# A change to a kernel

A Trainium2 kernel in Tile. Each change is traced through the code before it is run; then its result is given, and at the end why.

## The inputs

From the reference program:

~~~python
D_MODEL = 2048
BATCH = 1
SEQ = 256
DEPTH = 2
MLSTM_HEADS = 4
MLSTM_V_DIM = D_MODEL // (2 * MLSTM_HEADS)
MLSTM_QK_DIM = MLSTM_V_DIM // 2
MLSTM_CHUNK = 64
CONV_WIDTH = 4
HEAD_DIM = 64
ATTN_HEADS = D_MODEL // (2 * HEAD_DIM)
KV_HEADS = 4
WINDOW = 128
ATTN_BLOCK = WINDOW
D_FF = 4 * D_MODEL
NORM_EPS = 1e-6
N_MOD = 6
MLSTM_QK_W = MLSTM_HEADS * MLSTM_QK_DIM
MLSTM_V_W = MLSTM_HEADS * MLSTM_V_DIM
ATTN_Q_W = ATTN_HEADS * HEAD_DIM
ATTN_KV_W = KV_HEADS * HEAD_DIM
D_MIX = MLSTM_V_W + ATTN_Q_W
IN_SIZES = (MLSTM_QK_W, MLSTM_QK_W, MLSTM_V_W, MLSTM_V_W, MLSTM_HEADS, MLSTM_HEADS, ATTN_Q_W, ATTN_KV_W, ATTN_KV_W)
D_IN = sum(IN_SIZES)
kernel_name = 'hymba_mlstm_swa_sink_alibi_sandwich_adaln'
_drawn_inputs = setup_inputs
def setup_inputs(seed: int = 0) -> dict:
    key = jax.random.key(seed)
    ks = jax.random.split(key, 24)
    nrm = jax.random.normal
    L = DEPTH
    def gain(k, shape):
        return 1.0 + 0.05 * nrm(k, shape, jnp.float32)
    return {
        'x': nrm(ks[0], (BATCH, SEQ, D_MODEL), jnp.float32),
        'c': nrm(ks[1], (BATCH, D_MODEL), jnp.float32),
        'w_ada': 0.5 * D_MODEL ** -0.5 * nrm(ks[2], (L, D_MODEL, N_MOD * D_MODEL), jnp.float32),
        'b_ada': 0.02 * nrm(ks[3], (L, N_MOD * D_MODEL), jnp.float32),
        'g_pre_mix': gain(ks[4], (L, D_MODEL)),
        'g_post_mix': gain(ks[5], (L, D_MODEL)),
        'g_pre_mlp': gain(ks[6], (L, D_MODEL)),
        'g_post_mlp': gain(ks[7], (L, D_MODEL)),
        'w_in': D_MODEL ** -0.5 * nrm(ks[8], (L, D_MODEL, D_IN), jnp.float32),
        'conv_w': CONV_WIDTH ** -0.5 * nrm(ks[9], (L, CONV_WIDTH, 2 * MLSTM_QK_W), jnp.float32),
        'conv_b': 0.02 * nrm(ks[10], (L, 2 * MLSTM_QK_W), jnp.float32),
        'b_i': 0.1 * nrm(ks[11], (L, MLSTM_HEADS), jnp.float32),
        'b_f': jnp.linspace(3.0, 6.0, MLSTM_HEADS, dtype=jnp.float32)[None, :] + 0.1 * nrm(ks[12], (L, MLSTM_HEADS), jnp.float32),
        'g_mlstm_head': gain(ks[13], (L, MLSTM_HEADS, MLSTM_V_DIM)),
        'g_attn_out': gain(ks[14], (L, ATTN_Q_W)),
        'attn_sinks': 0.5 * nrm(ks[15], (L, ATTN_HEADS), jnp.float32),
        'w_out': D_MIX ** -0.5 * nrm(ks[16], (L, D_MIX, D_MODEL), jnp.float32),
        'w_up': D_MODEL ** -0.5 * nrm(ks[17], (L, D_MODEL, D_FF), jnp.float32),
        'w_down': D_FF ** -0.5 * nrm(ks[18], (L, D_FF, D_MODEL), jnp.float32),
    }
def setup_inputs(seed=0):
    import zlib
    import numpy as np
    out = dict(_drawn_inputs(seed))
    spreads = {}
    factors = {'g_post_mlp': 2.854,
     'conv_b': 8.0,
     'b_i': 64.0,
     'g_mlstm_head': 21.615,
     'g_attn_out': 11.638,
     'g_post_mix': 2.751,
     'attn_sinks': 3.57}
    for name, (base, spread) in spreads.items():
        noise = np.random.default_rng([zlib.crc32(name.encode()), seed]).standard_normal(out[name].shape)
        drawn = base * np.exp(spread * noise) if base else spread * noise
        out[name] = jnp.asarray(drawn.astype(out[name].dtype))
    for name, factor in factors.items():
        out[name] = (out[name] * factor).astype(out[name].dtype)
    return out
~~~

## The kernel

This version passes the check below. Parts that the changes do not touch are left out, as marked.

~~~python
from contextlib import ExitStack, nullcontext
import concourse.bass as bass
import concourse.tile as tile
from concourse import mybir
from concourse._compat import with_exitstack
F32 = mybir.dt.float32
F32R = mybir.dt.float32r
BF16 = mybir.dt.bfloat16
I32 = mybir.dt.int32
AF = mybir.ActivationFunctionType
ALU = mybir.AluOpType
AX = mybir.AxisListType
PSUM = bass.MemoryType.PSUM
P = 128
D = 2048
KT = D // P
S = 256
DEPTH = 2
EPS = 1e-6
NH = 4
DK = 128
DV = 256
BIG = 1e30
NL = 234
O_GPM, O_GPL, O_CW, O_CB, O_GM, O_GA, O_SK, O_BI = 0, 16, 32, 64, 72, 80, 88, 104
O_BA, O_GQM, O_GQL = 106, 202, 218
NCOL = DEPTH * NL
K_ID, K_DIST, K_CAUS = 0, 128, 512
NCONST = 640
@with_exitstack
def hymba_kernel(ctx: ExitStack, tc: tile.TileContext, x_d, c_d, cols_d, cons_d, wada_d,
                 wst_d, wsu_d, win_d, wg_d, wout_d, wup_d, wdn_d, out_d):
    nc = tc.nc
    G = nc.gpsimd
    strict = {"on": False, "last": {}}
    class Engine:
        def __init__(self, engine):
            self.engine = engine
# ... lines 39 to 43 left out
            def pinned(*args, **kw):
                if not strict["on"]:
                    with tc.issue_after(last):
                        return make(*args, **kw)
                made = tc.keep_in_program_order(make(*args, **kw))
                strict["last"][self] = made.ins
                return made
            return pinned
    V, A, T = Engine(nc.vector), Engine(nc.scalar), Engine(nc.tensor)
    def pool(name, bufs=1, **kw):
        return ctx.enter_context(tc.tile_pool(name=name, bufs=bufs, **kw))
# ... lines 55 to 63 left out
    smp = pool("small", bufs=4)
# ... lines 65 to 68 left out
    x = xp.tile([P, 2, D], F32, name="x")
    cols = cp.tile([P, NCOL], F32, name="cols")
    cons = cp.tile([P, NCONST], F32, name="cons")
    cact = cp.tile([P, D], F32, name="cact")
    zrow = cp.tile([4, P], F32, name="zrow")
    orow = cp.tile([4, P], F32, name="orow")
# ... lines 75 to 77 left out
    eps = cp.tile([P, 1], F32, name="eps")
# ... lines 79 to 81 left out
    YW = 2 * (DV + 1)
    CH = [slice(c * 512, (c + 1) * 512) for c in range(4)]
    TK = [slice(0, P), slice(P, S)]
    def ytile(name):
        return yp.tile([P, YW], F32, tag="y", name=name)[:, 0:512]
    def both_parts(name):
        return htp.tile([P, 4, 2, S], F32R, tag="ht", name=name)
    def square_sum(src, acc, name, **kw):
        jk = jkp.tile([P, 512], BF16, tag="jk", name=name)
        return A.activation(jk[:, :src.shape[-1]], src, AF.Square, accum_out=acc, **kw).ins
    def lcol(l, off, n):
        base = l * NL + off
        return cols[:, base:base + n]
    hold = {"hi": None, "lo": None, "ada": None}
    def rsqrt(ssq, n_over, n, name):
        v, y, t = [smp.tile([P, n], F32, tag=f"rs_{a}", name=f"{name}_{a}") for a in "vyt"]
        V.tensor_scalar(v, ssq, 1.0 / n_over, EPS, ALU.mult, ALU.add)
        V.tensor_scalar(y.bitcast(I32), v.bitcast(I32), -0.5, 1597463007.0, ALU.mult, ALU.add)
        V.tensor_scalar(v, v, -0.5, None, ALU.mult)
        for _ in range(3):
            V.tensor_tensor(t, y, y, ALU.mult)
            V.tensor_tensor(t, t, v, ALU.mult)
            last = V.scalar_tensor_tensor(y, t, 1.5, y, ALU.add, ALU.mult)
        hold["ada"] = last.ins
        return y
    def rsqrt_one(ssq, n_over, name):
        h, y, t = [smp.tile([P, 1], F32, tag=f"rs_{a}", name=f"{name}_{a}") for a in "vyt"]
        A.activation(y, ssq, AF.Sqrt, bias=eps, scale=1.0 / n_over)
        V.tensor_scalar(h, ssq, -0.5 / n_over, -0.5 * EPS, ALU.mult, ALU.add)
        V.reciprocal(y, y)
        V.tensor_scalar(t, y, y, h, ALU.mult, ALU.mult)
        V.scalar_tensor_tensor(y, t, 1.5, y, ALU.add, ALU.mult)
        return y
    SHA, SCA, GTA, SHM, SCM, GTM = range(6)
    plan = []
    def halves(kind, l, u, src):
        return [("w", [((kind, l, u), 8 * i)], src[i]) for i in range(2)]
    def ada_items(l, vs, j0=0, j1=KT // 2):
        return [("a", l, v, jp) for jp in range(j0, j1) for v in vs]
    def weave(ws, *segments):
        at = {}
        for ads, start, upto in segments:
            for k, a in enumerate(ads):
                at.setdefault(start + int(k * (upto - start) / len(ads)), []).append(a)
        for n, w in enumerate(ws):
            plan.append(w)
            plan.extend(at.pop(n, []))
        assert not at
    UV0, UKV, UQ0, UQ1, UQM, UKM, UV1, UO0, UO1 = range(9)
    FIRST = (UV0, UKV, UQ0, UQ1)
    NUP = (4, 2)
    LAST = (0, 1, 2, 3)
# ... lines 134 to 174 left out
    LA, RING, AHEAD = 2, 4, 5
    raws, splits, elsewhere = {}, {}, {}
    st = {"load": 0, "split": 0, "mm": 0, "ahead": LA + 1}
    modc = [colp.tile([P, 6, KT], F32, name=f"modc{l}") for l in range(DEPTH)]
    modn = {}
    def load_to(n):
        while st["load"] <= min(n, len(loads) - 1):
            k = st["load"]
            raw = rawp.tile([P, 2048], F32, tag="raw", name=f"raw{k}")
            nc.sync.dma_start(raw, loads[k])
            raws[k] = raw
            st["load"] += 1
    def behind(what):
        return tc.issue_after(hold[what]) if hold[what] is not None else nullcontext()
# ... lines 189 to 206 left out
    def ada_until(l, *vs, n=KT):
        while any(modn.get((l, v), 0) < n for v in vs):
            ada_op()
    def split_hi():
        s = st["split"]
        n, unit, kt, k0 = subs[s]
        while ada_fifo and ada_fifo[0][0] < n - 3:
            ada_op()
        load_to(n + AHEAD)
        raw = raws[n][:, k0 * 512:(k0 + 2) * 512].rearrange("p (a b) -> p a b", a=2)
        if s in elsewhere:
            hi, lo = elsewhere.pop(s)()
        else:
            hi = hip.tile([P, 2, 512], F32R, tag="whi", name=f"whi{s}")
            lo = lop.tile([P, 2, 512], F32R, tag="wlo", name=f"wlo{s}")
        with behind("hi"):
            A.activation(hi, raw, AF.Copy)
        splits[s] = (unit, kt, hi, lo, raw)
    def split_lo():
        s = st["split"]
        n = subs[s][0]
        unit, kt, hi, lo, raw = splits[s]
        if ada_fifo and ada_fifo[0][0] < n:
            ada_op()
        with behind("lo"):
            V.tensor_tensor(lo, raw, hi.bitcast(F32), ALU.subtract)
        splits[s] = (unit, kt, hi, lo)
        st["split"] += 1
    def split():
        split_hi()
        split_lo()
    def split_to(n):
        while st["split"] < min(n, len(subs)):
            split()
    def prefill(n=LA):
        split_to(st["mm"] + n)
    def take():
        s = st["mm"]
        st["mm"] += 1
        return splits.pop(s)
    class Task:
        def __init__(self, gen):
            self.gen, self.done = gen, False
            tasks.append(self)
        def advance(self):
            try:
                next(self.gen)
            except StopIteration:
                self.done = True
                tasks.remove(self)
        def finish(self):
            n = 0
            while not self.done:
                n += 1
                assert n < 500
                self.advance()
                if n > 3:
                    side()
    tasks = []
    live = {"x": 0, "w": 0, "t": 0, "q": 0}
    def side():
        for t in list(tasks):
            if not t.done:
                t.advance()
    def xalloc(name):
        live["x"] += 1
        assert live["x"] <= 4, name
        return ps_x.tile([P, 512], F32, tag="x", name=name)
    def xdone(n=1):
        live["x"] -= n
    class Unit:
        def __init__(self, name, unit, nk, act, body, spare=False, banks=2):
            self.unit, self.nk, self.act, self.body, self.spare = unit, nk, act, body, spare
            self.started = [False] * banks
            if spare:
                self.ps = [xalloc(f"{name}_{b}") for b in range(banks)]
            else:
                self.ps = [ps_mm.tile([P, 512], F32, tag="mm", name=f"{name}_{b}") for b in range(banks)]
        def mm(self, slab, **kw):
            unit, kt0, hi, lo = slab
            assert unit == self.unit, (unit, self.unit)
            for k in range(2):
                xh, xl = self.act(kt0 + k)
                self.body(self, xh, xl, hi[:, k, :], lo[:, k, :], kt0 + k, **kw)
        def slabs(self, n):
            for _ in range(n):
                prefill(st["ahead"])
                side()
                self.mm(take())
        def slabs_by_token(self):
            prefill(RING)
            four = [take() for _ in range(4)]
            for tok in range(2):
                for s in four:
                    if tok == 0:
                        side()
                    self.mm(s, toks=(tok,))
        def run(self, deep=0):
            self.slabs(self.nk // 2 - deep)
            for _ in range(deep):
                st["ahead"] += 1
                self.slabs(1)
            st["ahead"] = LA + 1
            return self.ps
        def products(self, o, b, pairs, kt):
            last = kt == self.nk - 1
            for i, (a, w) in enumerate(pairs):
                T.matmul(o, a, w, start=not self.started[b], stop=last and i == 2, skip_group_check=True)
                self.started[b] = True
    def body_xs(u, xh, xl, wh, wl, kt, toks=(0, 1)):
        for tok in toks:
            h, l_ = xh[:, TK[tok]], xl[:, TK[tok]]
            pairs = ((h, wh), (l_, wh), (h, wl)) if len(toks) > 1 else ((h, wh), (h, wl), (l_, wh))
            u.products(u.ps[tok], tok, pairs, kt)
    def body_ws(u, xh, xl, wh, wl, kt):
        for j in range(4):
            cs = slice(j * P, (j + 1) * P)
            u.products(u.ps[j // 2][:, (j % 2) * S:(j % 2) * S + S], j // 2,
                       ((wh[:, cs], xh), (wh[:, cs], xl), (wl[:, cs], xh)), kt)
    ONES = [(j, w) for j in range(4) for w in (1, 0)]
    TWOS = [(j + k, w) for j in (0, 2) for w in (1, 0) for k in range(2)]
    def body_wide(u, xh, xl, wh, wl, kt):
        for j, wide in ONES if kt % 8 else TWOS:
            cs = slice(j * P, (j + 1) * P)
            if wide:
                T.matmul(u.ps[j], wh[:, cs], u.act.both(kt), start=kt == 0, stop=False, skip_group_check=True)
            else:
                T.matmul(u.ps[j][:, 0:S], wl[:, cs], xh, start=False, stop=kt == u.nk - 1, skip_group_check=True)
    def body_mix(u, xh, xl, wh, wl, kt):
        for j in range(2):
            cs = slice(j * P, (j + 1) * P)
            u.products(u.ps[0][:, j * S:j * S + S], 0, ((wh[:, cs], xh), (wh[:, cs], xl), (wl[:, cs], xh)), kt)
        for tok in range(2):
            h, l_ = xh[:, TK[tok]], xl[:, TK[tok]]
            u.products(u.ps[1][:, tok * S:tok * S + S], 1,
                       ((h, wh[:, 256:512]), (l_, wh[:, 256:512]), (h, wl[:, 256:512])), kt)
    def pair(b):
        return b.rearrange("p (j t) -> p j t", j=2)
    gps = {}
    def gate_rows(l, v):
        while modn.get((l, v), 0) < KT or live["x"] > 3:
            yield
        ps = xalloc(f"psg{l}_{v}")
        T.transpose(ps[0:KT, 0:P], modc[l][:, v, :], ident)
        row = smp.tile([P, 4, P], F32, tag="hf", bufs=2, name=f"grow{l}_{v}")[0:KT, 0, :]
        V.tensor_copy(row, ps[0:KT, 0:P])
        xdone()
        dr = drp.tile([KT, P], F32, tag="gdr", name=f"gdr{l}_{v}")
        nc.sync.dma_start(dr, row)
        gp = gpp.tile([P, D], F32, tag="gp", name=f"gp{l}_{v}")
        nc.sync.dma_start(gp, dr.rearrange("a b -> (a b)").partition_broadcast(P))
        gps[l, v] = gp
    class PreNorm:
        def __init__(self, tag, l, vsc, vsh, yg=None, ssy=None):
            self.tag, self.l, self.vsc, self.vsh, self.yg, self.ssy = tag, l, vsc, vsh, yg, ssy
            self.xn, self.groups, self.r, self.sums = {}, {}, {}, {}
        def gain(self, tok):
            tot = smp.tile([P, 1], F32, tag="ssq1", name=f"sst{self.tag}_{tok}")
            V.tensor_reduce(tot, self.ssy[:, tok, :], AX.X, ALU.add)
            return rsqrt_one(tot, D, f"rp{self.tag}_{tok}")
        def sums_of(self, tok):
            if tok not in self.sums:
                self.sums[tok] = smp.tile([P, 3, 4], F32, tag="sums", name=f"sums{self.tag}_{tok}")
            return self.sums[tok]
        def old(self, tok, c):
            square_sum(x[:, tok, CH[c]], self.sums_of(tok)[:, 0, c:c + 1], f"jkx{self.tag}_{tok}_{c}")
        def branch(self, tok, c, waste):
            q, y = self.sums_of(tok), self.yg[c][tok]
            V.scalar_tensor_tensor(waste, y, 2.0, x[:, tok, CH[c]], ALU.mult, ALU.mult, accum_out=q[:, 1, c:c + 1])
            square_sum(y, q[:, 2, c:c + 1], f"jkb{self.tag}_{tok}_{c}")
        def step(self, c, tok, r, store=False):
            xc = x[:, tok, CH[c]]
            V.scalar_tensor_tensor(xc, self.yg[c][tok], r, xc, ALU.mult, ALU.add)
            if store:
                nc.sync.dma_start(out_d[tok, :, CH[c]], xc)
        def squares(self, tok):
            return smp.tile([P, 4], F32, tag="ssq4", name=f"sq{self.tag}_{tok}")
        def root(self, tok, sq):
            ssq = smp.tile([P, 1], F32, tag="ssq1", name=f"ssq{self.tag}_{tok}")
            V.tensor_reduce(ssq, sq, AX.X, ALU.add)
            self.r[tok] = rsqrt_one(ssq, D, f"rn{self.tag}_{tok}")
        def root_after(self, tok, r):
            q = smp.tile([P, 3], F32, tag="sums3", name=f"sum3{self.tag}_{tok}")
            v = smp.tile([P, 1], F32, tag="ssq1", name=f"ssq{self.tag}_{tok}")
            V.tensor_reduce(q, self.sums[tok], AX.X, ALU.add)
            V.tensor_scalar(v, q[:, 2:3], r, q[:, 1:2], ALU.mult, ALU.add)
            V.scalar_tensor_tensor(v, v, r, q[:, 0:1], ALU.mult, ALU.add)
            V.tensor_scalar(v, v, 0.0, 1.0 / D, ALU.max, ALU.mult)
            self.r[tok] = rsqrt_one(v, 1, f"rn{self.tag}_{tok}")
        def scale(self, tok, chunks, by=(1, 3)):
            for c in chunks:
                o = self.xn[c, tok] = ytile(f"xn{self.tag}_{c}_{tok}")
                if c in by:
                    A.activation(o, x[:, tok, CH[c]], AF.Copy, scale=self.r[tok])
                else:
                    V.tensor_scalar(o, x[:, tok, CH[c]], self.r[tok], None, ALU.mult)
        def norm(self, tok):
            sq = self.squares(tok)
            for c in range(4):
                square_sum(x[:, tok, CH[c]], sq[:, c:c + 1], f"jk{self.tag}_{tok}_{c}")
            self.root(tok, sq)
            self.scale(tok, range(4))
        def group(self, g, tok):
            hh, hl, mods, hf = self.begin(g, tok)
            ps = xalloc(f"pst{self.tag}_{g}_{tok}")
            for k in range(4):
                T.transpose(ps[:, k * P:(k + 1) * P], self.xn[g, tok][:, k * P:(k + 1) * P], ident)
            def scaled(ks):
                for k in ks:
                    A.activation(hf[:, k, :], ps[:, k * P:(k + 1) * P], AF.Identity, bias=mods[k][1], scale=mods[k][0])
                if 3 in ks:
                    xdone()
            return (lambda: scaled((0, 1)), lambda: scaled((2, 3)), lambda: A.activation(hh, hf, AF.Copy),
                    lambda: V.tensor_tensor(hl, hf, hh.bitcast(F32), ALU.subtract))
        def whole_group(self, g, tok):
            for f in self.group(g, tok):
                f()
        def group_fast(self, g, tok, between):
            hh, hl, mods, hf = self.begin(g, tok)
            ps = [xalloc(f"pst{self.tag}_{g}_{tok}_{i}") for i in range(2)]
            pk = [ps[k // 2][:, (k % 2) * P:(k % 2 + 1) * P] for k in range(4)]
            for k in range(4):
                T.transpose(pk[k], self.xn[g, tok][:, k * P:(k + 1) * P], ident)
            for k, (gc, sc) in enumerate(mods):
                A.activation(hh[:, k, :], pk[k], AF.Identity, bias=sc, scale=gc)
            between()
            for i in range(2):
                kk = slice(2 * i, 2 * i + 2)
                for k in range(2 * i, 2 * i + 2):
                    V.tensor_scalar(hf[:, k, :], pk[k], mods[k][0], mods[k][1], ALU.mult, ALU.add)
                V.tensor_tensor(hl[:, kk, :], hf[:, kk, :], hh[:, kk, :].bitcast(F32), ALU.subtract)
            xdone(2)
        def begin(self, g, tok):
            tag, l = self.tag, self.l
            ada_until(l, self.vsc, self.vsh, n=4 * g + 4)
            if g not in self.groups:
                self.groups[g] = both_parts(f"ht{tag}_{g}")
            hh, hl = [self.groups[g][:, :, a, TK[tok]] for a in range(2)]
            mods = [[modc[l][:, v, kt:kt + 1] for v in (self.vsc, self.vsh)] for kt in range(4 * g, 4 * g + 4)]
            return hh, hl, mods, smp.tile([P, 4, P], F32, tag="hf", bufs=2, name=f"hf{tag}_{g}_{tok}")
        def turn_in(self, xnT, tok, g0=0):
            for g in range(g0, 4):
                ps = xalloc(f"pst{self.tag}_{g}_{tok}")
                for k in range(4):
                    T.transpose(ps[:, k * P:(k + 1) * P], self.xn[g, tok][:, k * P:(k + 1) * P], ident)
                o = xnT[g][:, :, TK[tok]]
                p4 = ps.rearrange("p (k t) -> p k t", k=4)
                if g % 2:
                    A.activation(o, p4, AF.Copy)
                else:
                    V.tensor_copy(o, p4)
                xdone()
        def modulate(self, e, xnT, hfp):
            tag, l, g = self.tag, self.l, e // 2
            ada_until(l, self.vsc, self.vsh, n=2 * e + 2)
            if g not in self.groups:
                self.groups[g] = both_parts(f"ht{tag}_{g}")
            hh, hl = [self.groups[g][:, 2 * (e % 2):2 * (e % 2) + 2, a, :] for a in range(2)]
            hf = hfp.tile([P, 2, S], F32, tag="r", name=f"hfs{tag}_{e}")
            for k in range(2):
                kt = 2 * e + k
                src = xnT[g][:, kt % 4, :]
                gc, sc = [modc[l][:, v, kt:kt + 1] for v in (self.vsc, self.vsh)]
                if k % 2:
                    A.activation(hf[:, k, :], src, AF.Identity, bias=sc, scale=gc)
                else:
                    V.tensor_scalar(hf[:, k, :], src, gc, sc, ALU.mult, ALU.add)
            A.activation(hh, hf, AF.Copy)
            V.tensor_tensor(hl, hf, hh.bitcast(F32), ALU.subtract)
        def __call__(self, kt):
            t = self.groups[kt // 4][:, kt % 4]
            return t[:, 0, :], t[:, 1, :]
        def both(self, kt):
            return self.groups[kt // 4][:, kt % 4].rearrange("p a t -> p (a t)")
    def in_ht(t):
        v = t.rearrange("p (a k) b s -> p a k (b s)", a=2)
        return v[:, 0], v[:, 1]
    def in_s(tiles):
        return [t.rearrange("p (k b) s -> p k (b s)", k=2) for t in tiles]
    def spread(s0, places, later):
        for i, t in enumerate(places):
            elsewhere[s0 + 1 + i] = lambda t=t: t
        for i, f in enumerate(later):
            elsewhere[s0 + 8 + i] = f
    def turn(units, evac, early, nrm, make, staged=None):
        s0 = st["mm"]
        units[0].slabs(1)
        split_to(s0 + 7)
        rest = []
        for i, u in enumerate(units[1:]):
            if early is not None and i == 3:
                early(0)
            side()
            rest.append((u, take()))
            u.mm(rest[-1][1], toks=(0,))
            split_to(s0 + 8 + (early is not None))
        strict["on"] = True
        for u, slab in rest[:6]:
            u.mm(slab, toks=(1,))
        ahead = st["split"] > s0 + 8
        evac(0)
        r = nrm.gain(0)
        if not ahead:
            split_hi()
        nrm.root_after(0, r)
        nrm.step(0, 0, r)
        nrm.scale(0, (0,), ())
        nrm.step(1, 0, r)
        nrm.scale(0, (1,), ())
        steps = nrm.group(0, 0)
        units[-1].mm(rest[6][1], toks=(1,))
        for f in steps[:3]:
            f()
        nrm.step(2, 0, r)
        if not ahead:
            split_lo()
        split_hi()
        if early is not None:
            early(1)
        steps[3]()
        nrm.step(3, 0, r)
        split_lo()
        evac(1)
        steps = nrm.group(1, 0)
        unit = make[0]()
        four = [take() for _ in range(2)]
        for slab in four:
            unit.mm(slab, toks=(0,))
        r = nrm.gain(1)
        steps[0]()
        nrm.root_after(1, r)
        steps[1]()
        steps[2]()
        nrm.step(0, 1, r)
        nrm.scale(1, (0,), ())
        nrm.step(1, 1, r)
        nrm.scale(1, (1,), ())
        split_hi()
        steps[3]()
        def between():
            split_lo()
            nrm.step(2, 1, r)
        nrm.group_fast(0, 1, between)
        four.append(take())
        unit.mm(four[2], toks=(0,))
        steps = nrm.group(1, 1)
        unit.mm(four[0], toks=(1,))
        unit.mm(four[1], toks=(1,))
        split_hi()
        for f in steps:
            f()
        split_lo()
        nrm.step(3, 1, r)
        four.append(take())
        unit.mm(four[3], toks=(0,))
        for slab in four[2:]:
            unit.mm(slab, toks=(1,))
        units = [unit]
        strict["on"] = False
        hold["hi"], hold["lo"], hold["ada"] = [strict["last"][e] for e in (A, V, V)]
        for tok in range(2):
            nrm.scale(tok, range(2, 4))
        if staged:
            order, wide, small, done = staged
            xnT = {g: wide.tile([P, 4, S], F32, tag="sl", name=f"xnT{nrm.tag}_{g}") for g in (2, 3)}
            for tok in range(2):
                nrm.turn_in(xnT, tok, 2)
            strict["last"].clear()
            for m in make[1:]:
                units.append(m())
                units[-1].slabs(4)
            for e in range(4, 8):
                nrm.modulate(e, xnT, small)
                for u in order:
                    units[u].slabs(1)
                    if e == 7 and u < 3:
                        done(u, units[u])
            return units
        for g in (2, 3):
            for tok in range(2):
                nrm.whole_group(g, tok)
        strict["last"].clear()
        for m in make[1:]:
            units.append(m())
            units[-1].slabs(4)
        return units
    crow = gpp.tile([P, D], F32, tag="gp", name="crow")[0:1, :]
    nc.sync.dma_start(crow, c_d)
    nc.sync.dma_start(cols, cols_d)
    nc.sync.dma_start(cons, cons_d)
    for tok in range(2):
        nc.sync.dma_start(x[:, tok, :], x_d[tok])
    for c in range(4):
        ps = xalloc(f"psc{c}")
        T.matmul(ps, orow[0:1, :], crow[:, CH[c]], start=True, stop=True)
        sg = ytile(f"sgc{c}")
        A.activation(sg, ps, AF.Sigmoid)
        V.tensor_tensor(cact[:, CH[c]], ps, sg, ALU.mult)
        xdone()
    hT = PreNorm("a0", 0, SCA, SHA)
    starts = []
    for l in range(DEPTH):
        L = str(l)
        def unit(u, body, nm, spare=False):
            return Unit(f"{nm}{L}", ("in", l, u), KT, hT, body, spare)
        if l == 0:
            with tc.tile_pool(name="start", bufs=1) as stp, tc.tile_pool(name="start2", bufs=2) as stp2:
                xnT = [stp.tile([P, 4, S], F32, name=f"xnT{g}") for g in range(4)]
# ... lines 615 to 617 left out
                first = [unit(UV0, body_xs, "vm0"), unit(UKV, body_mix, "kva"),
                         unit(UQ0, body_ws, "qa0", True), unit(UQ1, body_ws, "qa1", True)]
                for e in range(8):
                    hT.modulate(e, xnT, stp2)
# ... lines 622 to 625 left out
        qkp = mix.enter_context(tc.tile_pool(name="qk" + L, bufs=3))
        vp = mix.enter_context(tc.tile_pool(name="v" + L, bufs=1))
        tp = mix.enter_context(tc.tile_pool(name="tmp" + L, bufs=2))
        fl = {}
        def walloc(name, count=1):
            live["w"] += count
            assert live["w"] <= 7, name
            return tp.tile([P, 384], F32, tag="w", bufs=7, name=name)
        def talloc(name):
            live["t"] += 1
            assert live["t"] <= 3, name
            return tp.tile([P, 2, S], F32, tag="t2k", bufs=3, name=name)
        ha = {}
        kaT = vp.tile([P, 2, S], F32, name=f"kaT{L}")
        vat = vp.tile([P, 2, S], F32, name=f"vat{L}")
        ssa = smp.tile([P, 2, 4], F32, tag="ssa", name=f"ssa{L}")
        mx, nm, sm, es = [vp.tile([P, 16, 2], F32, name=f"{n}{L}") for n in ("mx", "nm", "sm", "es")]
        sk = lcol(l, O_SK, 16)
        def evac_kv(ps):
            A.activation(kaT, pair(ps[0]), AF.Copy)
            A.activation(vat, pair(ps[1]), AF.Copy)
            fl["kv"] = True
            yield
        def evac_qa(un, u):
            live["q"] += 1
            qa = qkp.tile([P, 4, S], F32, tag="qk", name=f"qa{L}_{u}")
            for b in range(2):
                A.activation(qa[:, 2 * b:2 * b + 2, :], pair(un.ps[b]), AF.Copy, scale=0.125)
            if un.spare:
                xdone(2)
            fl["qa", u] = qa
            yield
        def by_group(t, u, i):
            return t.rearrange("p (u a i b) c -> p u i a b c", u=2, a=2, i=2, b=2)[:, u, i]
        def swa_pair(h, po):
            u, j, heads = h // 8, h % 4, (h, h + 4)
            live["w"] += 2
            pss = [xalloc(f"pss{L}_{g}") for g in heads]
            for c0, c1, tok, keys in ((0, P, 0, TK[0]), (P, 3 * P, 1, slice(0, S))):
                for a in range(2):
                    rows = slice(64 * a, 64 * a + 64)
                    T.matmul(pss[a][:, c0:c1], fl["qa", u][rows, j, TK[tok]], kaT[rows, u, keys],
                             start=True, stop=True)
            yield
            s = [walloc(f"s{L}_{g}", 0) for g in heads]
            for a, g in enumerate(heads):
                V.scalar_tensor_tensor(s[a], dist, -(2.0 ** (-8.0 * (g + 1) / 16.0)), pss[a][:, 0:384],
                                       ALU.mult, ALU.add)
                xdone()
                V.tensor_reduce(mx[:, g, 0:1], s[a][:, 0:P], AX.X, ALU.max)
                V.tensor_reduce(mx[:, g, 1:2], s[a][:, P:384], AX.X, ALU.max)
# ... lines 677 to 683 left out
            for a, g in enumerate(heads):
                while live["x"] > 3:
                    yield
                pt = xalloc(f"pt{L}_{g}")
                for b in range(3):
                    T.transpose(pt[:, b * P:(b + 1) * P], s[a][:, b * P:(b + 1) * P], ident)
                yield
                sT = walloc(f"sT{L}_{g}", 0)
                A.activation(sT, pt[:, 0:384], AF.Copy)
                xdone()
                yield
                vs = slice((g // 4) * 64, (g // 4) * 64 + 64)
                c0 = (2 * a + h % 2) * 64
                o0, o1 = po[:, c0:c0 + 64], po[:, 256 + c0:256 + c0 + 64]
                T.matmul(o0, sT[:, 0:P], vat[:, 0, vs], start=True, stop=True)
                T.matmul(o1, sT[:, P:2 * P], vat[:, 0, vs], start=True, stop=False)
                T.matmul(o1, sT[:, 2 * P:3 * P], vat[:, 1, vs], start=False, stop=True)
                live["w"] -= 1
        def swa_out(g, po):
# ... lines 703 to 712 left out
            for b in range(2):
# ... lines 714 to 717 left out
                V.tensor_tensor(o.rearrange("p a (h d) -> p a h d", h=2),
                                po[:, b * 256:b * 256 + 256].rearrange("p (a h d) -> p a h d", a=2, h=2),
                                smg[:, :, :, b].unsqueeze(3).broadcast_to([P, 2, 2, 64]), ALU.mult)
            xdone()
            yield
            for b in range(2):
                jk = jkp.tile([P, 512], BF16, tag="jk", name=f"jka{L}_{g}_{b}")
# ... lines 725 to 727 left out
        def swa():
            while ("qa", 0) not in fl or "kv" not in fl:
                yield
            pairs = [8 * u + 2 * i + b for u in range(2) for i in range(2) for b in range(2)]
            fly, nxt, outs, po = [], 0, [], None
            while nxt < 8 or fly or outs:
                for f in list(fly):
                    try:
                        next(f[0])
                    except StopIteration:
                        fly.remove(f)
                        live["q"] -= f[1] % 4 == 3
                        if f[1] % 2:
                            outs.append(swa_out(f[1] // 2, f[2]))
                            po = None
                for o in list(outs):
                    try:
# ... lines 745 to 758 left out
            sst = smp.tile([P, 2], F32, tag="ssq2", name=f"ssat{L}")
# ... lines 760 to 767 left out
        def conv_silu(ps, u, out_scale):
# ... lines 769 to 771 left out
            z = qkp.tile([P, 4, S], F32, tag="qk", name=f"z{L}_{u}")
# ... lines 773 to 792 left out
        wg = tp.tile([P, KT, 8], F32, tag="wg", bufs=1, name=f"wg{L}")
        wgh = tp.tile([P, KT, 8], F32R, tag="wgh", bufs=1, name=f"wgh{L}")
        wgl = tp.tile([P, KT, 8], F32R, tag="wgl", bufs=1, name=f"wgl{L}")
        gc = vp.tile([P, 20], F32, name=f"gc{L}")
        mp = vp.tile([4, 1], F32, name=f"mp{L}")
        def gates():
# ... lines 799 to 812 left out
            r1 = smp.tile([P, 2, S], F32, tag="hf", bufs=2, name=f"rows1{L}")
            r2 = smp.tile([P, 2, S], F32, tag="hf", bufs=2, name=f"rows2{L}")
# ... lines 815 to 853 left out
            while live["x"] > 3:
                yield
            psc = xalloc(f"pscol{L}")
            for i, (r_, c) in enumerate(((u_, 0), (u_, 1), (ub, 0), (emm, 0), (emm, 1))):
                T.transpose(psc[:, 4 * i:4 * i + 4], r_[:, TK[c]], ident[0:4, 0:4])
            V.tensor_copy(gc, psc[:, 0:20])
            xdone()
            live["t"] -= 1
            fl["g"] = g_
        va = {}
        frs = vp.tile([P, NH, 2], F32, name=f"frs{L}")
        def head(tok, h):
            return va[tok, h // 2][:, h % 2, 0:DV]
        def evac_v(ps, u):
            for tok in range(2):
                v_ = yp.tile([P, YW], F32, tag="y", name=f"va{L}_{tok}_{u}").rearrange("p (h d) -> p h d", h=2)
                G.memset(v_[:, :, DV:DV + 1], 1.0)
                A.activation(v_[:, :, 0:DV], pair(ps[tok]), AF.Copy)
                va[tok, u] = v_
            yield
        def mlstm_weights(h):
            pg = xalloc(f"pg{L}_{h}")
            T.matmul(pg[:, 0:S], ident[0:4, h:h + 1].broadcast_to([4, P]), fl["g"], start=True, stop=True)
            tm = walloc(f"tm{L}_{h}")
            for c in range(2):
                V.tensor_tensor(tm[:, TK[c]], pg[:, TK[c]], caus, ALU.add)
            V.tensor_copy(tm[:, S:S + P], pg[:, TK[1]])
            xdone()
            yield
            e = walloc(f"E{L}_{h}")
# ... lines 884 to 889 left out
            while live["x"] > 3:
                yield
            pq = xalloc(f"pq{L}_{h}")
            q, k = fl["z", 0], fl["z", 1]
            T.matmul(pq[:, 0:S], k[:, h, TK[0]], q[:, h, :], start=True, stop=True)
            T.matmul(pq[:, S:S + P], k[:, h, TK[1]], q[:, h, TK[1]], start=True, stop=True)
            V.tensor_tensor(e, e, pq[:, 0:384], ALU.mult)
            xdone()
            fl["E", h] = e
            yield
        def mlstm_w():
            while "g" not in fl or ("z", 1) not in fl:
                yield
            for h in range(NH):
                while live["x"] > 3 or live["w"] > 5:
                    yield
                yield from mlstm_weights(h)
            live["q"] -= 2
        def mlstm_out():
            while ("E", NH - 1) not in fl or (1, 1) not in va or "swa" not in fl:
                yield
            for h in range(NH):
                while live["x"] > 2:
                    yield
                ssm = smp.tile([P, 2], F32, tag="ssm", name=f"ssm{L}_{h}")
                rd = smp.tile([P, 2], F32, tag="rd", name=f"rd{L}_{h}")
                e = fl["E", h]
                pn = [xalloc(f"pn{L}_{h}_{c}") for c in range(2)]
                v0, v1 = [va[c, h // 2][:, h % 2, :] for c in range(2)]
                T.matmul(pn[0][:, 0:DV + 1], e[:, 0:P], v0, start=True, stop=True)
                T.matmul(pn[1][:, 0:DV + 1], e[:, P:2 * P], v0, start=True, stop=False)
                T.matmul(pn[1][:, 0:DV + 1], e[:, 2 * P:3 * P], v1, start=False, stop=True)
                live["w"] -= 1
                dn = smp.tile([P, 2], F32, tag="dn", name=f"dn{L}_{h}")
# ... lines 924 to 930 left out
                for c in range(2):
                    square_sum(pn[c][:, 0:DV], ssm[:, c:c + 1], f"jkm{L}_{h}_{c}", scale=rd[:, c:c + 1])
                    A.activation(head(c, h), pn[c][:, 0:DV], AF.Copy)
                xdone(2)
                rr = rsqrt(ssm, DV, 2, f"rm{L}_{h}")
                V.tensor_tensor(frs[:, h, :], rr, rd, ALU.mult)
                fl["hm", h] = True
                yield
        def ogate(ps, u):
# ... lines 940 to 944 left out
            yield
            while ("hm", 2 * u + 1) not in fl:
                yield
            for tok in range(2):
# ... lines 949 to 951 left out
            live["t"] -= 2
            fl["og", u] = True
        cg = {}
        def concat(i):
            while ("swa" if i < 2 else ("og", i - 2)) not in fl:
                yield
            gains = lcol(l, O_GA + 4 * i, 4) if i < 2 else lcol(l, O_GM + 4 * (i - 2), 4)
            def src(tok, k):
                if i < 2:
                    return ha[i, tok][:, k * P:(k + 1) * P]
                return va[tok, i - 2][:, k // 2, (k % 2) * P:(k % 2 + 1) * P]
            ct = both_parts(f"ct{L}_{i}")
            hh, hl = ct[:, :, 0, :], ct[:, :, 1, :]
            for q in range(2):
                while live["x"] > 3:
                    yield
                ps = xalloc(f"psct{L}_{i}_{q}")
                for kk in range(2):
                    for tok in range(2):
                        T.transpose(ps[:, kk * S + tok * P:kk * S + (tok + 1) * P], src(tok, 2 * q + kk), ident)
                for kk in range(2):
# ... lines 973 to 975 left out
                    V.scalar_tensor_tensor(hl[:, k, :], pk, gains[:, k:k + 1], hh[:, k, :].bitcast(F32),
                                           ALU.mult, ALU.subtract)
                xdone()
                yield
            cg[i] = (hh, hl)
# ... lines 981 to 999 left out
        Task(conv_silu(unit(UKM, body_ws, "km").run(), 1, 1.0))
        fl["gates"] = True
        Task(mlstm_w())
        Task(evac_v(unit(UV1, body_xs, "vm1").run(), 1))
        Task(mlstm_out())
        Task(ogate(unit(UO0, body_xs, "om0").run(), 0))
        uo1 = unit(UO1, body_xs, "om1")
        uo1.slabs(3)
        tcs = [Task(concat(0))]
        uo1.slabs(2)
        tcs.append(Task(concat(1)))
        uo1.slabs(3)
        tcs.append(Task(concat(2)))
        Task(ogate(uo1.ps, 1))
        tcs.append(Task(concat(3)))
        cT = lambda kt: (cg[kt // 4][0][:, kt % 4, :], cg[kt // 4][1][:, kt % 4, :])
        yg = [[None, None] for _ in range(4)]
        ssy = smp.tile([P, 2, 4], F32, tag="ssy", name=f"ssy{L}")
        hT2 = PreNorm("m" + L, l, SCM, SHM, yg, ssy)
        def evac_out(ps, c, tok):
            yg[c][tok] = ytile(f"yg{L}_{c}_{tok}")
            square_sum(ps[tok], ssy[:, tok, c:c + 1], f"jko{L}_{c}_{tok}")
            V.tensor_tensor(yg[c][tok], ps[tok], gps[l, GTA][:, CH[c]], ALU.mult)
            hT2.branch(tok, c, ps[tok])
            for k in ((0, 1), (2, 3), (), ())[c]:
                hT2.old(tok, k)
        def evac_out_task(ps, c):
            for tok in range(2):
                evac_out(ps, c, tok)
            yield
        tes = []
        for c in range(4):
            un = Unit(f"op{L}_{c}", ("out", l, c), KT, cT, body_xs)
            if c == 2:
                mlp = ExitStack()
                mlp.enter_context(tc.tile_pool(name="page" + L, bufs=1)).tile([P, 160], F32, name=f"page{L}")
                sp = mlp.enter_context(tc.tile_pool(name="s" + L, bufs=3))
                rp = mlp.enter_context(tc.tile_pool(name="r" + L, bufs=2))
                def s_place(i):
                    return in_s([sp.tile([P, 4, S], F32R, tag=f"s{a}", name=f"hi{L}_{i}{a}") for a in "hl"])
                spread(st["mm"] + 8, [s_place(i) for i in range(3)], [lambda i=i: s_place(3 + i) for i in range(3)])
            if c == 0:
                tcs[0].finish()
                tcs[1].finish()
                un.slabs(3)
                tcs[2].finish()
                un.slabs(2)
                tcs[3].finish()
                mix.close()
                un.slabs(3)
                ada_until(l, GTA)
                gate_a.finish()
            elif c < 3:
                un.run(3 if c == 2 else 0)
            if c < 3:
                tes.append(Task(evac_out_task(un.ps, c)))
        for t in tes:
            t.finish()
        sT_ = {}
        ysum = [[None, None] for _ in range(4)]
        ssm_ = smp.tile([P, 2, 4], F32, tag="ssy", name=f"ssm_{L}")
        nxt = PreNorm(f"a{l + 1}", l + 1, SCA, SHA, ysum, ssm_) if l + 1 < DEPTH else PreNorm("f", l, 0, 0, ysum, ssm_)
        def s_tiles(u):
            sT_[u] = [sp.tile([P, 4, S], F32R, tag=f"s{a}", name=f"s{a}{L}_{u}") for a in "hl"]
            return sT_[u]
        def evac_up(un, u):
            ps = un.ps
            sh, sl = s_tiles(u)
            for b in range(2):
                r = rp.tile([P, 2, S], F32, tag="r", name=f"r{L}_{u}_{b}")
# ... lines 1070 to 1074 left out
                if un.spare:
                    xdone()
                yield
        def evac_up_wide(un, u):
            ps = un.ps
            sh, sl = s_tiles(u)
            for b in range(2):
                r = rp.tile([P, 2, S], F32, tag="r", name=f"r{L}_{u}_{b}")
                shb = sh[:, 2 * b:2 * b + 2, :]
                for k in range(2):
                    A.activation(r[:, k, :], ps[2 * b + k][:, S:2 * S], AF.Copy)
                for k in range(2):
                    V.tensor_tensor(r[:, k, :], ps[2 * b + k][:, 0:S], r[:, k, :], ALU.add)
                if un.spare:
                    xdone(2)
                V.scalar_tensor_tensor(r, r, 0.0, r, ALU.max, ALU.mult)
                A.activation(shb, r, AF.Copy)
                V.tensor_tensor(sl[:, 2 * b:2 * b + 2, :], r, shb.bitcast(F32), ALU.subtract)
                yield
        def evac_up_tokens(un, u):
            ps = un.ps
            sh, sl = s_tiles(u)
            for tok in range(2):
                r = rp.tile([P, 2, S], F32, tag="r", name=f"r{L}_{u}_{tok}")
                A.activation(r, pair(ps[tok]), AF.Relu)
                V.tensor_tensor(r, r, r, ALU.mult)
                yield
                pt = ps[tok]
                for k in range(4):
                    T.transpose(pt[:, k * P:(k + 1) * P], r[:, k // 2, (k % 2) * P:(k % 2 + 1) * P], ident)
                p4 = pt.rearrange("p (k t) -> p k t", k=4)
                A.activation(sh[:, :, TK[tok]], p4, AF.Copy)
                V.tensor_tensor(sl[:, :, TK[tok]], p4, sh[:, :, TK[tok]].bitcast(F32), ALU.subtract)
                yield
        tups = {}
        def up_done(u, un):
            tups[u] = Task((evac_up if u else evac_up_tokens)(un, u))
        tc.keep_in_program_order(A.activation(smp.tile([P, 1], F32, tag="ssq1", name=f"table{L}"), eps, AF.Sqrt))
        ups = turn([un] * 8, lambda tok: evac_out(un.ps, 3, tok), None, hT2,
                   [lambda u=u: Unit(f"up{L}_{u}", ("up", l, u), KT, hT2, body_ws if u else body_xs, u > 1)
                    for u in range(NUP[l])], None if l else (LAST, sp, rp, up_done))
        if l:
            for u, un in enumerate(ups):
                un.slabs(4)
                up_done(u, un)
        gate_m = Task(gate_rows(l, GTM))
        def up(u):
            un = Unit(f"up{L}_{u}", ("up", l, u), KT, hT2, body_wide, u % 2 == 1 or u == 2, 4)
            un.run()
            tups[u] = Task(evac_up_wide(un, u))
        def evac_down(ps, e, c, tok):
            if e == 0:
                ysum[c][tok] = ytile(f"ys{L}_{c}_{tok}")
                A.activation(ysum[c][tok], ps[tok], AF.Copy)
                return
            yt = ysum[c][tok]
            V.tensor_tensor(yt, yt, ps[tok], ALU.add)
            if e == 7:
                square_sum(yt, ssm_[:, tok, c:c + 1], f"jkd{L}_{c}_{tok}")
                o = yt
                if c == 3:
                    o = smp.tile([P, 4, P], F32, tag="hf", bufs=2, name=f"yl{L}_{tok}").rearrange("p a b -> p (a b)")
                V.tensor_tensor(o, yt, gps[l, GTM][:, CH[c]], ALU.mult)
                ysum[c][tok] = o
                if l + 1 < DEPTH:
                    nxt.branch(tok, c, ps[tok])
                    for k in ((0, 1), (2, 3), (), ())[c]:
                        nxt.old(tok, k)
        def evac_down_task(un, e, c):
            for tok in range(2):
                evac_down(un.ps, e, c, tok)
            if un.spare:
                xdone(2)
            yield
        def down(e, c):
            def hs(kt):
                sh, sl = sT_[2 * e + kt // 4]
                return sh[:, kt % 4, :], sl[:, kt % 4, :]
            if c == 0:
                tups[2 * e].finish()
                tups[2 * e + 1].finish()
            return Unit(f"dn{L}_{e}_{c}", ("dn", l, (e, c)), 8, hs, body_xs, e > 0 and c < 2)
        for e in range(8):
            if e < 7:
                if 2 * e + 2 >= NUP[l]:
                    up(2 * e + 2)
            else:
                gate_m.finish()
            for c in range(4):
                previous, un = un, down(e, c)
                if (e, c) == (7, 3):
                    break
                if l == 0 and (e, c) == (7, 2):
                    continue
                deep = l == 0 and (e, c) == (7, 1)
                if deep:
                    later = [lambda: in_s([sp.tile([P, 4, S], F32R, tag=f"s{a}", name=f"hi0_{a}") for a in "hl"])]
                    spread(st["mm"] + 4, [in_ht(both_parts(f"hi{i}")) for i in range(3)], later)
                un.run(3 if deep else 0)
                td = Task(evac_down_task(un, e, c))
# ... lines 1175 to 1181 left out
        def evac_last(tok):
            evac_down(un.ps, 7, 3, tok)
        if l + 1 < DEPTH:
            hT = nxt
            starts = turn([previous] * 4 + [un] * 4, evac_last, lambda *a: evac_down(previous.ps, 7, 2, *a), hT,
                          [lambda: Unit(f"vm0{l + 1}", ("in", l + 1, UV0), KT, hT, body_xs),
                           lambda: Unit(f"kva{l + 1}", ("in", l + 1, UKV), KT, hT, body_mix)])
        else:
            un.slabs_by_token()
            strict["on"] = True
            for tok in range(2):
                evac_last(tok)
                r = nxt.gain(tok)
                for c in range(4):
                    nxt.step(c, tok, r, store=True)
            strict["on"] = False
            strict["last"].clear()
        mlp.close()
def kernel(**inputs):
    import numpy as _np
# ... lines 1202 to 1208 left out
    def colsof(m):
        return m.reshape(m.shape[0], -1, P).transpose(0, 2, 1)
    cols = _np.zeros((P, NCOL), f4)
    for l in range(Lr):
# ... lines 1213 to 1221 left out
        cols[:, b0 + O_GQL:b0 + O_GQL + 16] = colsof(a["g_post_mlp"])[l]
        cols[:, b0 + O_SK:b0 + O_SK + 16] = a["attn_sinks"][l][None, :]
        cols[0:4, b0 + O_BI] = a["b_i"][l]
        cols[4:8, b0 + O_BI] = a["b_f"][l]
    cons = _np.zeros((P, NCONST), f4)
    r = _np.arange(P)
    cons[:, K_ID:K_ID + P] = _np.eye(P, dtype=f4)
    d0 = r[:, None] - r[None, :]
    cur = _np.where(d0 >= 0, d0, BIG)
    prev = _np.where(d0 < 0, d0 + P, BIG)
    cons[:, K_DIST:K_DIST + 384] = _np.concatenate([cur, prev, cur], 1)
    cons[:, K_CAUS:K_CAUS + P] = _np.where(r[:, None] > r[None, :], BIG, 0.0)
    def tiles(w):
        Lw, K, N = w.shape
        return w.reshape(Lw, K // 1024, 2, 4, P, N // 512, 512).transpose(0, 5, 1, 2, 4, 3, 6).reshape(
            Lw, N // 512, K // 1024, 2, P, 2048)
# ... lines 1238 to 1265 left out
    for name, v in feeds.items():
        v = _np.ascontiguousarray(v)
        arrays[f"in_{name}_dram"] = v
        args.append(nc.dram_tensor(f"in_{name}_dram", v.shape, _mybir.dt.from_np(v.dtype), kind="ExternalInput").ap())
    args.append(nc.dram_tensor("out_0_dram", (2, P, D), _mybir.dt.float32, kind="ExternalOutput").ap())
# ... lines 1271 to 1275 left out
~~~

## The check

Each version is built for the chip and then run in the instruction-level simulator with its race detector on. The run must end, and the outputs must be finite and agree with the reference within bounds. A version can fail by a data race, a semaphore race, a deadlock, NaN or inf, wrong values, a read of memory that it has not written, or a refusal by the build. The simulator fills memory that was never written with NaN and refuses most reads of bytes that still belong to an earlier tile. Tile gives a tile its slot at its first write; tiles of one tag take their slots in the order in which the code first writes them, while other ready work may be reordered; a deadlock over slots is found when the kernel is built.

## Change 1, to the kernel above

~~~diff
--- before.py
+++ after.py
@@ -488,6 +488,11 @@
             elsewhere[s0 + 1 + i] = lambda t=t: t
         for i, f in enumerate(later):
             elsewhere[s0 + 8 + i] = f
+    def idle_products(w, n):
+        ps = xalloc(f"idle{st['mm']}")
+        for _ in range(n):
+            T.matmul(ps, w[:, 0, 0:P], w[:, 1, :], start=True, stop=True)
+        xdone()
     def turn(units, evac, early, nrm, make, staged=None):
         s0 = st["mm"]
         units[0].slabs(1)
@@ -501,52 +506,51 @@
             u.mm(rest[-1][1], toks=(0,))
             split_to(s0 + 8 + (early is not None))
         strict["on"] = True
-        for u, slab in rest[:6]:
+        for u, slab in rest[:5]:
             u.mm(slab, toks=(1,))
         ahead = st["split"] > s0 + 8
         evac(0)
-        r = nrm.gain(0)
+        r0 = nrm.gain(0)
         if not ahead:
             split_hi()
-        nrm.root_after(0, r)
-        nrm.step(0, 0, r)
+        nrm.root_after(0, r0)
+        nrm.step(0, 0, r0)
         nrm.scale(0, (0,), ())
-        nrm.step(1, 0, r)
+        if early is not None:
+            early(1, 1)
+        nrm.step(1, 0, r0)
         nrm.scale(0, (1,), ())
-        steps = nrm.group(0, 0)
-        units[-1].mm(rest[6][1], toks=(1,))
-        for f in steps[:3]:
-            f()
-        nrm.step(2, 0, r)
         if not ahead:
             split_lo()
         split_hi()
+        split_lo()
+        steps = nrm.group(0, 0)
+        for u, slab in rest[5:]:
+            u.mm(slab, toks=(1,))
+        for f in steps[:3]:
+            f()
         if early is not None:
-            early(1)
+            early(1, 2)
         steps[3]()
-        nrm.step(3, 0, r)
-        split_lo()
         evac(1)
         steps = nrm.group(1, 0)
         unit = make[0]()
         four = [take() for _ in range(2)]
         for slab in four:
             unit.mm(slab, toks=(0,))
-        r = nrm.gain(1)
+        idle_products(four[0][2], 12)
+        r1 = nrm.gain(1)
         steps[0]()
-        nrm.root_after(1, r)
+        nrm.root_after(1, r1)
         steps[1]()
         steps[2]()
-        nrm.step(0, 1, r)
+        nrm.step(0, 1, r1)
         nrm.scale(1, (0,), ())
-        nrm.step(1, 1, r)
+        nrm.step(1, 1, r1)
         nrm.scale(1, (1,), ())
         split_hi()
         steps[3]()
-        def between():
-            split_lo()
-            nrm.step(2, 1, r)
-        nrm.group_fast(0, 1, between)
+        nrm.group_fast(0, 1, split_lo)
         four.append(take())
         unit.mm(four[2], toks=(0,))
         steps = nrm.group(1, 1)
@@ -556,7 +560,9 @@
         for f in steps:
             f()
         split_lo()
-        nrm.step(3, 1, r)
+        for tok, r in ((0, r0), (1, r1)):
+            for c in (2, 3):
+                nrm.step(c, tok, r)
         four.append(take())
         unit.mm(four[3], toks=(0,))
         for slab in four[2:]:
@@ -1032,7 +1038,7 @@
             un = Unit(f"op{L}_{c}", ("out", l, c), KT, cT, body_xs)
             if c == 2:
                 mlp = ExitStack()
-                mlp.enter_context(tc.tile_pool(name="page" + L, bufs=1)).tile([P, 160], F32, name=f"page{L}")
+                mlp.enter_context(tc.tile_pool(name="page" + L, bufs=1)).tile([P, 64], F32, name=f"page{L}")
                 sp = mlp.enter_context(tc.tile_pool(name="s" + L, bufs=3))
                 rp = mlp.enter_context(tc.tile_pool(name="r" + L, bufs=2))
                 def s_place(i):
@@ -1122,22 +1128,24 @@
             un = Unit(f"up{L}_{u}", ("up", l, u), KT, hT2, body_wide, u % 2 == 1 or u == 2, 4)
             un.run()
             tups[u] = Task(evac_up_wide(un, u))
-        def evac_down(ps, e, c, tok):
+        def evac_down(ps, e, c, tok, part=0):
             if e == 0:
                 ysum[c][tok] = ytile(f"ys{L}_{c}_{tok}")
                 A.activation(ysum[c][tok], ps[tok], AF.Copy)
                 return
             yt = ysum[c][tok]
-            V.tensor_tensor(yt, yt, ps[tok], ALU.add)
-            if e == 7:
-                square_sum(yt, ssm_[:, tok, c:c + 1], f"jkd{L}_{c}_{tok}")
-                o = yt
+            if part != 2:
+                V.tensor_tensor(yt, yt, ps[tok], ALU.add)
+                if e == 7:
+                    square_sum(yt, ssm_[:, tok, c:c + 1], f"jkd{L}_{c}_{tok}")
+            if e == 7 and part != 1:
+                o, waste = yt, ps[tok]
                 if c == 3:
-                    o = smp.tile([P, 4, P], F32, tag="hf", bufs=2, name=f"yl{L}_{tok}").rearrange("p a b -> p (a b)")
+                    o, waste = ps[tok], yt
                 V.tensor_tensor(o, yt, gps[l, GTM][:, CH[c]], ALU.mult)
                 ysum[c][tok] = o
                 if l + 1 < DEPTH:
-                    nxt.branch(tok, c, ps[tok])
+                    nxt.branch(tok, c, waste)
                     for k in ((0, 1), (2, 3), (), ())[c]:
                         nxt.old(tok, k)
         def evac_down_task(un, e, c):
~~~

### Trace

1. The diff in order.
 - New `idle_products`: one PSUM bank of tag "x", matmuls reading one slab's hi tile.
 - `turn`: `rest[:6]` becomes `rest[:5]`, with the last two second-token matmuls later. `r` is split into `r0` and `r1`.
 - `early(1)` becomes `early(1, 1)` and `early(1, 2)`. `split_lo` moves earlier.
 - 12 idle matmuls come after the unit's first two slabs.
 - `step(2,·)` and `step(3,·)` for both tokens move behind `group(1, 1)`.
 - The page tile goes from 160 to 64 floats.
 - `evac_down` gains `part`. For c = 3 the gained output goes into `ps[tok]` and the waste into `yt`, instead of an "hf" tile.

2. Idle products: are the operands legal? `four[0]` is `(unit, kt, hi, lo)`, so index 2 is hi, viewed as [128, 2, 512] F32R whether it comes from `hip`, `in_s` or `in_ht`. The stationary operand is `w[:, 0, 0:P]` (128×128), the moving one `w[:, 1, :]` (128×512), and the output 512 fp32 values: exactly one 2 KiB bank. Each matmul has start and stop set, so all twelve overwrite. Nobody reads the result. hi was written by `split_hi` before `take()`, and the same slab is read again by `unit.mm(four[0], toks=(1,))`, so its slot is still held.

3. Does the extra bank break the limit of four? With B banks live before, `group(1, 0)` holds one, whose `xdone` comes in `steps[1]`. The idle tile makes B+2 and drops straight to B+1. `group_fast` later needs B+2, as in the passing version. The peak does not rise, and the next holder of the idle slot waits for matmuls that depend only on a written slab.

4. Second-token matmuls. `rest` has seven entries, slabs s0+1 to s0+7. In the l = 0 down turn, units are four `previous` and four `un`, so rest[0..2] are `previous` and rest[3..6] `un`. `rest[:5]` therefore completes both banks of `previous`, and `early(1, 1)` reads `previous.ps[1]` after its last product. `evac(0)` needs only token 0, all issued in the loop. `evac(1)` follows `rest[5:]`. Closed for completeness of the sums.

5. Can a split before `rest[5:]` wait for a slab that `rest[5:]` still holds? For s0+8 in the out turn that would be a cycle under pinned order: the ACT split waits on a matmul that stands behind transposes needing later work.
 - Out turn: `early` is None, the split count is s0+8 after the loop, so `ahead` is False; s0+8 and s0+9 are split here. `spread` gave s0+8..s0+10 to `s_place(3..5)` in tags "sh"/"sl" with three slots; s0+8 needs s0+1's slot and s0+9 needs s0+2's, that is rest[0] and rest[1]. Both are in `rest[:5]`.
 - Down turn: the split count is s0+9, `ahead` is True, and only s0+9 is split. The "whi" order is s0, s0+4, s0+5, s0+6, s0+7, s0+9. The pool depth is unprinted, but `slabs_by_token` holds four slabs, so at least four is likely. With four, s0+9 takes a slot from s0+4 = rest[3], finished in `rest[:5]`.
 The next, s0+10 and s0+11, are split after `rest[5:]`. No cycle appears.

6. Split bookkeeping: `take` of s0+8 and s0+9 follows both `split_lo`s. Then `split_hi` and `group_fast(0, 1, split_lo)` make s0+10, and the next pair s0+11, each before its `take`. `between()` accepts `split_lo` with no arguments.

7. Lifetime of `r0`. It is a "rs_y" tile of `smp`, four slots. `gain(0)`, `root_after(0)`, `gain(1)` and `root_after(1)` make four tiles, all live when the deferred steps run. Is there a fifth inside the strict region? Printed callers of `rsqrt` and `rsqrt_one` are these and `mlstm_out`; `side()` is not called there. `ada_op` may run through the splits and is left out; the printed lines show it only ordered behind `hold["ada"]`. Four tiles fit exactly, and the older ones from an earlier turn had their last readers in its steps and its `scale`.

8. Deferred steps and tag "y". At most eight branch tiles are live; each of xn(0,0), xn(1,0), xn(0,1), xn(1,1) is first written directly after the step that frees one tile: step(0,0), step(1,0), step(0,1), step(1,1). So demand stays within eight without the four later steps. `scale(tok, range(2, 4))` follows them. Is x read stale? `branch` and `old` must see x before the update: token 1's branches end at `evac(1)`, before step(0,1). Chunks 2 and 3 are next read by the final `scale`, after the steps. This holds for both tokens.

9. `evac_down` with parts. `early(0)` has part 0, doing both halves. `early(1, 1)` does add and square sum; `early(1, 2)` does gain and branch, for c = 2 with waste `ps[1]`. `gain(1)` reads `ssm_[:, 1, :]` after c = 2 part 1 and c = 3. For 0 < e < 7 only the add remains, as before; e = 0 returns early.

10. c = 3 in PSUM. `V.tensor_tensor(ps, yt, gps)` writes fp32 to PSUM from two SBUF tensors. `branch` then takes `y = ps` and x from SBUF and writes `yt`; `step` takes `ps`, an SBUF scalar and x. Each VectorE instruction has at most one PSUM tensor input, the limit in the Trainium skill's PSUM page. ACT's `square_sum(ps)` and VectorE's branch share a bank, and Tile serialises same-bank accesses of two engines on a tile. Writing waste into `yt` must wait for ACT's earlier square of `yt`, a tracked write-after-read.

11. Are `un.ps` banks held too long? A four-bank non-spare `up` needs four "mm" slots, and the "x" limit takes the other four banks. In the down turn `previous` has two and `un` two. `make[0]` takes those of `previous`, whose last use is `early(1, 2)`, before it. The next "mm" request is `make[1]`, after step(3, 0) and step(3, 1). No wait runs backwards. In the last layer the store loop reads `ps[tok]` directly and nothing requests its bank afterwards.

12. The "hf" tag loses the `yl` tiles, so `group` hf tiles have both slots; `group(0, 0)` ends with `steps[3]` before `group(1, 0)` begins. The page tile shrinks, so space cannot tighten.

13. Weighing: the riskiest new accesses are the PSUM-resident c = 3 branch, read long after new units start, and the early split. The first is closed by the deferred steps standing ahead of `make[1:]`, the second by rest[3] lying in `rest[:5]`. Left over is the unseen `ada_op`. The forecast is a pass.

Verdict before the run: it passes the check (chance of passing: 85 in 100).

### Result

The version passed the check. It also gave the right result on a Trainium2 chip.

## Why change 1 passed

A near version deadlocked:

~~~text
DeadlockException: Deadlock detected!
Tile raw331_10051 (needed by I-10052, InstDMACopy from kernel.py::184) is waiting for a slot of tag 'raw' of pool 'raw' (bufs=6); all of that tag's slots are held by raw325_9567, raw326_9587, raw327_9605, raw328_9665, raw329_9681, raw330_9911.
Tile hfa1_1_0_9843 (needed by I-9886, InstActivation from kernel.py::48) is waiting for a slot of tag 'hf' of pool 'small' (bufs=2); all of that tag's slots are held by yl0_0_9763, yl0_1_9837.
If the tiles on a line above must be live at the same time, raise bufs= for their tag or give some of them another tag.
  line 1279, in kernel: with _tile.TileContext(nc) as tc:
~~~

From that version to this one:

~~~diff
--- before.py
+++ after.py
@@ -1140,11 +1140,11 @@
                     square_sum(yt, ssm_[:, tok, c:c + 1], f"jkd{L}_{c}_{tok}")
             if e == 7 and part != 1:
-                o = yt
+                o, waste = yt, ps[tok]
                 if c == 3:
-                    o = smp.tile([P, 4, P], F32, tag="hf", bufs=2, name=f"yl{L}_{tok}").rearrange("p a b -> p (a b)")
+                    o, waste = ps[tok], yt
                 V.tensor_tensor(o, yt, gps[l, GTM][:, CH[c]], ALU.mult)
                 ysum[c][tok] = o
                 if l + 1 < DEPTH:
-                    nxt.branch(tok, c, ps[tok])
+                    nxt.branch(tok, c, waste)
                     for k in ((0, 1), (2, 3), (), ())[c]:
                         nxt.old(tok, k)
~~~

The easiest place to break is tag "hf", which has two slots. In the down turn the diff moves `nrm.step(3, 0, r)`, the last reader of the gained token 0 chunk 3, from before `evac(1)` to after `group(1, 1)`. A result kept in "hf" would then hold its slot through all the groups.

The near version did that. First writes of "hf" run `yl0_0` in `evac(0)`, the tile of `group(0, 0)`, `yl0_1` in `evac(1)`, which takes the slot freed by `steps[3]()`, and then `hfa1_1_0` of `group(1, 0)`. The message has exactly that: `hfa1_1_0_9843` waits, both slots held by `yl0_0_9763` and `yl0_1_9837`. The steps that would free them are written later, behind `group(1, 0)` on a vector queue that `strict` keeps in program order. The waiting "raw" tile is likely the same stall further on.

Here `o, waste = ps[tok], yt` keeps the result in the matmul's own bank, so in this turn "hf" serves only groups. That bank is next wanted by `make[1:]`, after the four steps. The kernel before kept `yl` safely because `nrm.step(3, 0, r)` preceded `evac(1)`, leaving one slot circulating. The rule, a tile holds its slot until its last access, is shown by the message.

The trace in hindsight. The forecast was right. Step 12 carries the deciding fact, "loses the yl tiles", and step 11 closes the cost, the longer hold on `un.ps`. Step 12 does not set the deferred steps beside the two slots, so the cycle that the new line prevents is never drawn, and step 13 names only the PSUM-resident branch and the early split as the riskiest new accesses.

Step 1 is false in "for both tokens move behind `group(1, 1)`": three of the four move, since `nrm.step(3, 1, r)` already stood there. Step 5's slot depth is only likely, from `slabs_by_token`; the pool line is left out. Step 7 is false in its list of printed callers: `root` calls `rsqrt_one` too, though `turn` does not reach it. Step 7 also says that the printed lines show `ada_op` ordered behind `hold["ada"]`; they only set that entry. It leaves `ada_op` open, left out too; the pass settles that no slot cycle came of it in this build.

To carry over. When the last reader of a tile is moved later in a program-ordered stretch, list the first writes of its tag between the old and new place and count them against `bufs`. If the result moves to a PSUM bank instead, find the next request for that bank.
